# A change to a kernel

A Trainium2 kernel in raw Bass. Each change is traced through the code before it is run; then its result is given, and at the end why.

## The inputs

From the reference program:

~~~python
D_MODEL = 1024
BATCH = 1
SEQ = 256
DEPTH = 2
DEC_BATCH = 8
DEC_SEQ = 1
PAST_LEN = 1024
PAGE_SIZE = 128
HEAD_DIM = 128
ROPE_THETA = 500000.0
EPS = 1e-6
QBLK = 128
NEG = -1e30
N_EVEN = (DEPTH + 1) // 2
N_ODD = DEPTH // 2
A_HEADS = 4
A_QK_DIM = HEAD_DIM // 2
A_WIDTH = A_HEADS * HEAD_DIM
B_HEADS = 4
B_WIDTH = B_HEADS * HEAD_DIM
IDX_HEADS = 4
IDX_DIM = 64
IDX_TOPK = 256
C_HEADS = 4
C_WIDTH = C_HEADS * HEAD_DIM
CMP_BLK = 32
CMP_STRIDE = 16
CMP_HIDDEN = 256
SEL_BLK = 64
N_SEL = 16
C_WINDOW = 512
FORCE_BONUS = 1e4
D_PAIRS = ((128, 1), (512, 4), (2048, 16))
D_HEADS = 4
D_WIDTH = D_HEADS * HEAD_DIM
EVEN_SPLITS = (A_WIDTH, A_WIDTH, A_WIDTH, A_WIDTH, B_WIDTH, HEAD_DIM, HEAD_DIM, B_WIDTH, IDX_HEADS * IDX_DIM, IDX_DIM, IDX_HEADS)
E_EVEN = sum(EVEN_SPLITS)
ODD_SPLITS = (C_WIDTH, HEAD_DIM, HEAD_DIM, HEAD_DIM, HEAD_DIM, HEAD_DIM, HEAD_DIM, 3 * C_HEADS, C_WIDTH) + (D_WIDTH,) * (3 * len(D_PAIRS)) + (D_WIDTH,)
E_ODD = sum(ODD_SPLITS)
~~~

The reference program's inputs, by name, type and shape:

~~~text
x_prompt: float32 [1, 256, 1024]
x_sample: float32 [8, 1, 1024]
cache_a_k: float32 [1, 80, 128, 4, 2, 64]
cache_a_v: float32 [1, 80, 128, 4, 128]
cache_b_k: float32 [1, 80, 128, 128]
cache_b_v: float32 [1, 80, 128, 128]
cache_b_idx: float32 [1, 80, 128, 64]
cache_c_cmp_k: float32 [1, 80, 128, 128]
cache_c_cmp_v: float32 [1, 80, 128, 128]
cache_c_sel_k: float32 [1, 80, 128, 128]
cache_c_sel_v: float32 [1, 80, 128, 128]
state_c_win_k: float32 [1, 8, 512, 128]
state_c_win_v: float32 [1, 8, 512, 128]
state_d_k0: float32 [1, 8, 128, 4, 128]
state_d_v0: float32 [1, 8, 128, 4, 128]
state_d_k1: float32 [1, 8, 512, 4, 128]
state_d_v1: float32 [1, 8, 512, 4, 128]
state_d_k2: float32 [1, 8, 1024, 4, 128]
state_d_v2: float32 [1, 8, 1024, 4, 128]
page_table: int32 [8, 8]
pre_norm: float32 [2, 1024]
post_norm: float32 [2, 1024]
w_in_even: float32 [1, 1024, 3652]
w_out_even: float32 [1, 1024, 1024]
diff_lambda: float32 [1, 4, 64]
w_in_odd: float32 [1, 1024, 6924]
w_out_odd: float32 [1, 1024, 1024]
cmp_pos: float32 [1, 2, 32, 128]
cmp_w1: float32 [1, 2, 32, 128, 256]
cmp_w2: float32 [1, 2, 256, 128]
~~~

## The kernel

This version passes the check below. Parts that the changes do not touch are left out, as marked.

~~~python
import math
from contextlib import ExitStack
import numpy as np
import concourse.bass as bass
from concourse import mybir
F32 = mybir.dt.float32
I32 = mybir.dt.int32
ALU = mybir.AluOpType
ACT = mybir.ActivationFunctionType
AX = mybir.AxisListType
D = 1024
KT = D // 128
HD = 128
H = 4
NB = 8
# ... lines 16 to 45 left out
    at = 0
# ... lines 47 to 58 left out
        at, n = CONST[name]
# ... lines 60 to 114 left out
    at = 1804
    for g in range(3):
        for kind in "qk":
# ... lines 118 to 134 left out
TILES = dict(idx=8, b=8, c=8, w=4)
PER_VALUES = dict(b=2, c=2, w=4)
# ... lines 137 to 154 left out
def even_order():
# ... lines 156 to 158 left out
    def product():
        b, half = products.pop(0)
        return [("score_a", b, half)] + ([("bcast", b + 1)] if half and 0 < b < NB - 1 else [])
    lead = {gap: product() for gap in range(6, 16)}
    inside = {0: ("turn_x", 0, 1), 1: ("turn_x", 0, 2)}
    gaps = {0: [("xn", 0, 1), ("index",)],
            1: [("decode_rows", 0, 0), ("lam",), ("pos",)],
            2: [("cache", 0, 0), ("cache", 0, 1)],
            3: [("cache", 0, 2), ("cache", 0, 3), ("query", "idx"), ("queries_turn", "a")],
            4: [("bcast", 0), ("bcast", 1), ("own", "idx"), ("cache", 0, 4), keys[0], ("cache", 0, 5)],
# ... lines 169 to 212 left out
    values = [("a_values", b, half) for b in range(NB) for half in range(2)]
    for b in range(NB):
# ... lines 215 to 302 left out
        at = self.made % self.banks
        assert at + k <= self.banks
        self.made += k
        self.filling = self.view[:, at * 512:(at + k) * 512]
        return max(0, self.made - self.banks)
    def arrive(self, k=1):
        at = self.read % self.banks
# ... lines 310 to 312 left out
def ap(view, *dims, at=0):
    return bass.AP(view.tensor, view.offset + at, [list(view.ap[0])] + [list(d) for d in dims])
def build(nc, ins, outs):
    ctx = ExitStack()
    with ctx:
# ... lines 318 to 320 left out
        def sem(name):
            if name not in sems:
                sems[name] = ctx.enter_context(nc.semaphore(name))
            return sems[name]
# ... lines 325 to 336 left out
        NW = sb("NW", [128, D])
        PD = sb("PD", [128, 2048])
        QD = sb("QD", [128, NB, 32])
        KN = sb("KN", [128, 8])
        QB = sb("QB", [128, H, 8])
# ... lines 342 to 345 left out
        kcT = KC[:, 0:512].rearrange("p (b c) -> p b c", b=NB)
        VC = KC[0:64, 512:1536].rearrange("p (b d) -> p b d", b=NB)
# ... lines 348 to 351 left out
        KTs = NW[:, :].rearrange("p (a b) -> p a b", a=4)
        SRC = SA[0:32, 128:192]
        kept_blocks = PD[0:8, 1024:2048]
        NWP = flat[0:8, 2048:3072]
        wT = C("normw")
        SM = sb("SM", [128, 2, 768])
        SRA = SM[:, :, :].rearrange("p a c -> p (a c)")[0:64, 0:1040]
        HR = [SM[:, 0, 0:512], PD[:, 0:512]]
# ... lines 360 to 365 stand in the diff
        kcTp = sb("kcTp", [128, 16])
        VCp = sb("VCp", [16, HD])
        posT = sb("posT", [128, 64])
        W2 = sb("W2", [128, 2, 2, HD])
        bias1 = sb("bias1", [128, 2, 2])
# ... lines 371 to 378 left out
        table = sb("table", [8, NB], I32)
        tablef = sb("tablef", [8, NB])
        index = sb("index", [128, NB], I32)
        index2 = sb("index2", [128, 2, NB], I32)
        psum = ctx.enter_context(nc.psum_tensor("psum", [128, 8 * 512], F32))
        T = Ring(sem("T_full"), sem("T_free"), psum[:, 0:1024], 2)
        S = Ring(sem("S_full"), sem("S_free"), psum[:, 1024:2048], 2)
        P = Ring(sem("P_full"), sem("P_free"), psum[:, 2048:3072], 2)
        O = Ring(sem("O_full"), sem("O_free"), psum[:, 3072:3584], 1)
        DB = Ring(sem("D_full"), sem("D_free"), psum[:, 3584:4096], 1)
        own_bank = dict(idx=DB, b=DB, c=O, w=O)
# ... lines 390 to 422 left out
        def weights(name, parts, at=None):
# ... lines 424 to 460 left out
        def rows_of(event):
# ... lines 462 to 466 left out
            if kind == "keys" and a[1] < TILES[a[0]]:
                half, j = a[1] // 4, a[1] // 2 % 2
                if a[0] == "idx":
                    return [(f"idxk{half}", halves(ins["cache_b_idx"], half, range(NB), 256))]
# ... lines 471 to 527 left out
        def count(s, by=1):
            level[s.name] = level.get(s.name, 0) + by
            latest[:] = [s, level[s.name]]
            return level[s.name]
# ... lines 532 to 551 left out
        sc = HD ** -0.5
        for h in range(H):
# ... lines 554 to 683 left out
        def _(pe):
            mm = nc.tensor.matmul
            turned, used = {}, [0]
            def tr(out, in_):
                n = in_.shape[0]
                return nc.tensor.transpose(out, in_, C("ident", n)[:, 0:n])
# ... lines 690 to 696 left out
            def pos():
                pe.wait_ge(sem("extra_in"), 48)
                pe.wait_ge(T.free, T.claim())
                tr(T.filling[:, 0:64], posr).then_inc(T.full, 1)
# ... lines 701 to 723 left out
            def open_rows(l, i, t):
# ... lines 725 to 728 left out
                for k in range(KT // 2):
                    mm(P.filling[:, 0:n], xT[:, k, t * 128:(t + 1) * 128], w[:, k * n:(k + 1) * n],
                       start=k == 0, stop=False)
                begun["rows"] = KT // 2
            def prompt_rows(t, w, n):
# ... lines 734 to 738 left out
                for k in range(first, KT):
                    last = mm(out[:, 0:n], xT[:, k, t * 128:(t + 1) * 128], w[:, k * n:(k + 1) * n],
                              start=k == 0, stop=k == KT - 1)
                last.then_inc(P.full, 1)
            def decode_rows_of(w, n):
# ... lines 744 to 746 left out
                for k in range(KT):
                    for g in range(4):
                        last = mm(out[32 * g:32 * g + 8, 0:q], xTs[:, k, :], w[:, k * n + g * q:k * n + (g + 1) * q],
# ... lines 750 to 767 left out
            def cache(kv, b):
# ... lines 769 to 771 left out
                for rq in range(2):
                    pe.wait_ge(T.free, T.claim())
                    tp = T.filling
                    for j in range(4):
                        c = b % 2 * 1024 + (rq * 4 + j) * 128
                        last = tr(tp[:, j * 128:(j + 1) * 128], slot[:, c:c + 128])
# ... lines 778 to 781 left out
            def compress(kv, r):
# ... lines 783 to 793 left out
                for h in range(2):
                    last = mm(out[:, h * 512:(h + 1) * 512],
# ... lines 796 to 804 left out
            def second(kv, j):
# ... lines 806 to 809 left out
                for b in range(4 * j, 4 * j + 4):
                    for h in range(2):
                        last = mm(out[0:NC_S, (b % 4) * HD:(b % 4 + 1) * HD],
# ... lines 813 to 815 left out
            def kc_turn():
                pe.wait_ge(sem("kc_roped"), due("pe", "kc_roped"))
                for half in range(2):
                    pe.wait_ge(T.free, T.claim())
                    tp = T.filling
                    for j in range(4):
                        b = half * 4 + j
                        last = tr(tp[:, j * 128:j * 128 + NC_S], kc_rows[0:NC_S, b * HD:(b + 1) * HD])
                    last.then_inc(T.full, 1)
            def do_prep(l, k):
# ... lines 826 to 830 left out
                for j, (t, _, c, w) in enumerate(p["blocks"]):
                    last = tr(tp[0:w, j * 128:(j + 1) * 128], zt[l][t][:, c:c + w])
                last.then_inc(T.full, 1)
                turned["prep", p["n"]] = T.made
            def scores(n):
# ... lines 836 to 842 left out
                for c, q, k in u["scores"]:
                    last = mm(out[:, c:c + k.shape[-1]], q, k, start=True, stop=True)
# ... lines 845 to 850 left out
            def probs(n):
# ... lines 852 to 855 left out
                for i0 in range(0, len(blocks), 4):
                    pe.wait_ge(T.free, T.claim())
                    tp = T.filling
                    for j, (m, k) in enumerate(blocks[i0:i0 + 4]):
                        c = m * u["nk"] + k * u["kw"]
                        last = tr(tp[0:u["kw"], j * 128:(j + 1) * 128], SM[:, n % 2, c:c + u["kw"]])
# ... lines 862 to 864 left out
            def output(n):
# ... lines 866 to 871 left out
                for m in range(u["pmaps"]):
                    for k in range(u["kt"]):
                        i = m * u["kt"] + k
                        last = mm(out[:, m * HD:(m + 1) * HD], PT[0:u["kw"], i * 128:(i + 1) * 128],
# ... lines 876 to 878 left out
            def index_turn():
# ... lines 880 to 882 left out
                for j in (0, 1):
                    pe.wait_ge(T.free, T.claim())
                    tp = T.filling
                    for i in range(4):
                        h, t = 2 * j + i // 2, i % 2
                        last = tr(tp[0:64, i * 128:(i + 1) * 128], z[t][:, ZE["qi"] + 64 * h:ZE["qi"] + 64 * h + 64])
# ... lines 889 to 891 left out
                for t in (0, 1):
                    last = tr(tp[0:64, t * 128:(t + 1) * 128], z[t][:, ZE["ki"]:ZE["ki"] + 64])
                last.then_inc(T.full, 1)
                turned["index"] = T.made
            def index_scores():
                pe.wait_ge(T.free, turned["index"])
                for t in (0, 1):
                    nk = 128 * (t + 1)
                    for j in (0, 1):
                        pe.wait_ge(S.free, S.claim())
                        out = S.filling
                        for i in (0, 1):
                            last = mm(out[:, i * nk:(i + 1) * nk],
# ... lines 905 to 908 left out
            query_of = dict(idx=(ZE["qi"], 64, ZE["ki"], "qi"), b=(ZE["qb"], HD, ZE["kb"], "kb"),
                            c=(ZO["qc"], HD, None, "qc"))
            key_of = dict(c="ksel", w="kwin")
            value_of = dict(b=(0, ZE["vb"], 2), c=(1, ZO["vsel"], 1), w=(1, ZO["vwin"], 2))
            def query(kind):
                q, w, k, name = query_of[kind]
                zs = zt[1 if kind == "c" else 0][2]
                roped(name, 2)
# ... lines 917 to 923 stand in the diff
                turned["query"] = T.made
                turned["key", kind] = T.made
            def key(kind):
                roped(key_of[kind], 2)
                k = ZO[key_of[kind]]
                pe.wait_ge(T.free, T.claim())
                tp = T.filling
                tr(tp[0:HD, 0:8], zt[1][2][0:8, k:k + HD]).then_inc(T.full, 1)
                turned["key", kind] = T.made
            def own(kind):
                w = 64 if kind == "idx" else HD
# ... lines 935 to 937 left out
                for b in range(NB):
                    g = 32 * (b % 4)
                    last = mm(bank.filling[g:g + 32, 0:8], QD[0:w, b, :], KN[0:w, :], start=b < 4, stop=b >= 4)
                last.then_inc(bank.full, 1)
                mark(("own_used", kind), bank.full, bank.made)
            def head_weights():
                pe.wait_ge(O.free, O.claim())
                mm(O.filling[:, 0:4], C("e128", 8), zt[0][2][0:8, ZE["wi"]:ZE["wi"] + 4], start=True, stop=True)\
                    .then_inc(O.full, 1)
            def keys(kind, s):
                w = 64 if kind == "idx" else HD
                if s >= 1:
                    half, j, pair = (s - 1) // 4, (s - 1) // 2 % 2, (s - 1) % 2
                    if (s - 1) % 4 == 0:
                        pe.wait_ge(DB.free, DB.claim())
                        if kind == "c":
                            if half == 0:
                                pe.wait_ge(sem("block_mask"), 1)
# ... lines 956 to 962 stand in the diff
                        last.then_inc(DB.full, 1)
                        mark(("keys_used", kind, s - 1), DB.full, DB.made)
                    else:
                        last.then_inc(sem("keys_used"), 1)
                        used[0] += 1
                        mark(("keys_used", kind, s - 1), sem("keys_used"), used[0])
                if s < TILES[kind]:
                    half, j, pair = s // 4, s // 2 % 2, s % 2
                    name = f"idxk{half}" if kind == "idx" else f"{kind}k{half}_{j}"
# ... lines 972 to 983 stand in the diff
                        release(name, T.full, T.made)
            def index_sum(part):
                pe.wait_ge(sem("relu_rows"), 1)
                pe.wait_ge(DB.free, DB.claim())
                n = 512 if part < 2 else 1
                mm(DB.filling[0:8, 0:n], small[:, 16:24], IR[:, part * 512:part * 512 + n],
                   start=True, stop=True).then_inc(DB.full, 1)
            def own_mask():
                pe.wait_ge(sem("kept"), 1)
                pe.wait_ge(O.free, O.claim())
                mm(O.filling[:, 0:1], C("e128", 8), small[0:8, 50:51], start=True, stop=True).then_inc(O.full, 1)
            def mask_keys(half):
                pe.wait_ge(sem("kept"), 1)
                pe.wait_ge(O.free, O.claim())
                mm(O.filling[:, :], C("e128", 8), kept_keys[:, half * 512:(half + 1) * 512],
                   start=True, stop=True).then_inc(O.full, 1)
            def dec_new_T(rows, n):
                pe.wait_ge(T.free, T.claim())
                tp = T.filling
                for g in range(n):
                    last = tr(tp[0:8, g * rows:(g + 1) * rows], PN[0:rows, g, :])
                last.then_inc(T.full, 1)
            def turn(kind):
                sr = SR[0] if kind == "b" else SR[1]
                pe.wait_ge(sem("dec_probs"), due("pe", "dec_probs"))
                for r in range(TILES[kind]):
# ... lines 1010 to 1012 left out
                    last = tr(tp[:, r % 4 * 128:r % 4 * 128 + 128], sr[:, r * 128:(r + 1) * 128])
# ... lines 1014 to 1017 left out
            def values(kind, s):
                tiles, per = TILES[kind], PER_VALUES[kind]
                l, v, i = value_of[kind]
                if s == 0:
# ... lines 1022 to 1024 left out
                    mm(DB.filling[0:32, 0:HD], PNT[0:8, 0, 0:32], zt[l][2][0:8, v:v + HD], start=True, stop=False)
# ... lines 1026 to 1029 left out
                for b in range(per * s, per * s + per):
                    for r in range(tiles):
                        c = ((b % per) * tiles + r) * HD
                        g = 32 * (r % 4)
                        last = mm(out[g:g + 32, 0:HD], PD[:, r * 256 + b * 32:r * 256 + b * 32 + 32],
                                  slot[:, c:c + HD], start=b == 0 and 0 < r < 4,
                                  stop=b == NB - 1 and r >= tiles - 4)
                if b == NB - 1:
# ... lines 1038 to 1043 left out
            def spread(kind):
                pe.wait_ge(sem("dec_head"), due("pe", "dec_head"))
                pe.wait_ge(O.free, O.claim())
                mm(O.filling[0:8, :], C("bm32"), HR[0 if kind in "ab" else 1], start=True, stop=True).then_inc(O.full, 1)
            def queries_turn(g):
# ... lines 1049 to 1052 left out
                for h in range(H):
                    last = tr(T.filling[:, h * 8:h * 8 + 8], z[0:8, q + 128 * h:q + 128 * h + 128])
                last.then_inc(T.full, 1)
                turned["queries"], turned["group"] = T.made, g
            def on_all_rows(bank, b):
                pe.wait_ge(T.free, turned["queries"])
                pe.wait_ge(bank.free, bank.claim())
                for h in range(H):
                    last = tr(bank.filling[:, h * 128:(h + 1) * 128], ap(QB[:, h, b:b + 1], [0, 128]))
# ... lines 1062 to 1065 left out
            def own_a():
                pe.wait_ge(sem("own_a"), 1)
                pe.wait_ge(DB.free, DB.claim())
                mm(DB.filling[0:64, 0:8], C("e64", 8), small[0:8, 32:40], start=True, stop=True).then_inc(DB.full, 1)
            def a_scores(half):
                pe.wait_ge(sem("scored"), n_products)
                pe.wait_ge(DB.free, DB.claim())
                for j in range(4):
                    r = half * 4 + j
                    last = tr(DB.filling[0:64, j * 128:(j + 1) * 128], SA[:, r * 64:(r + 1) * 64])
                last.then_inc(DB.full, 1)
            def a_turn():
# ... lines 1078 to 1080 left out
                for r in range(ROWS):
                    last = tr(tp[:, r * 64:(r + 1) * 64], SRA[:, r * 128:(r + 1) * 128])
                last.then_inc(T.full, 1)
                dec_new_T(64, 1)
            def a_values(b, half):
                if b + half == 0:
                    pe.wait_ge(sem("pd_pairs"), 1)
                    pe.wait_ge(S.free, S.claim(2))
                    mm(S.filling[0:32, 0:512], PNT[0:8, 1, 0:32], zt[0][2][0:8, ZE["va"]:ZE["va"] + 512],
# ... lines 1090 to 1093 left out
                for j in range(4):
                    r, g = half * 4 + j, 32 * j
                    last = mm(S.filling[g:g + 32, 0:512], PD[:, r * 256 + b * 32:r * 256 + b * 32 + 32],
                              slot[:, j * 512:(j + 1) * 512], start=b + half == 0 and j > 0,
                              stop=b == NB - 1 and half == 1)
                if b == NB - 1 and half == 1:
# ... lines 1100 to 1104 left out
            def fold_in():
# ... lines 1106 to 1108 left out
                for j in range(4):
                    c = ZO["kcr"] if j < 2 else ZO["vcr"]
                    last = tr(tp[:, j * 128:(j + 1) * 128], zt[1][j % 2][:, c:c + 128])
                last.then_inc(T.full, 1)
                turned["fold"] = T.made
            def fold(kv, half):
# ... lines 1115 to 1117 left out
                for r in range(16 * half, 16 * half + 16):
# ... lines 1119 to 1124 left out
                    last = mm(out[g:g + NC_P, 0:CH], ap(QK[:, 5, at:at + 1], [CS, NC_P]),
# ... lines 1126 to 1131 left out
            def hidden(kv):
# ... lines 1133 to 1135 left out
                for h in range(2):
                    last = mm(out[:, h * 16:h * 16 + NC_P], PT[:, 512 + h * 128:512 + (h + 1) * 128],
                              C("fold")[:, 0:NC_P], start=True, stop=True)
                last.then_inc(T.full, 1)
            def second_prompt(kv):
                pe.wait_ge(sem("gelu"), due("pe", "gelu"))
                pe.wait_ge(O.free, O.claim())
                for h in range(2):
                    last = mm(O.filling[0:NC_P, 0:HD], BM[:, h * 16:h * 16 + NC_P], W2[:, kv, h, :],
                              start=h == 0, stop=h == 1)
                last.then_inc(O.full, 1)
            def key_prompt():
                pe.wait_ge(sem("kcp_roped"), 1)
                pe.wait_ge(T.free, T.claim())
                tr(T.filling[:, 0:NC_P], BM[0:NC_P, 128:256]).then_inc(T.full, 1)
                turned["key_prompt"] = T.made
            def cmp_scores():
# ... lines 1153 to 1155 left out
                for b in range(NB):
                    last = mm(out[0:32, 0:NC_S], QD[:, b, :], kcT[:, b, 0:NC_S], start=b == 0, stop=b == NB - 1)
                last.then_inc(DB.full, 1)
            def cmp_turn():
                pe.wait_ge(sem("dec_probs"), due("pe", "dec_probs"))
                pe.wait_ge(T.free, T.claim())
                tr(T.filling[0:NC_S, 0:32], SRC[:, 0:NC_S]).then_inc(T.full, 1)
            def cmp_values():
                pe.wait_ge(sem("imp_in"), 1)
                pe.wait_ge(O.free, O.claim())
                mm(O.filling[0:8, 0:NSEL], small[0:NC_S, 24:32], C("overlap", NC_S), start=True, stop=True)\
# ... lines 1167 to 1170 left out
                for b in range(NB):
                    g = 32 * (b % 4)
                    last = mm(out[g:g + 32, 0:HD], PD[0:NC_S, b * 32:b * 32 + 32], VC[0:NC_S, b, :],
                              start=b < 4, stop=b >= NB - 4)
# ... lines 1175 to 1178 left out
            def d_scores():
                pe.wait_ge(sem("own_d"), 1)
                pe.wait_ge(O.free, O.claim())
                mm(O.filling[0:32, 0:12], C("e32", 8), small[0:8, 32:44], start=True, stop=True).then_inc(O.full, 1)
# ... lines 1183 to 1231 left out
        def _(eng):
            act = nc.scalar.activation
            copy = nc.scalar.copy
# ... lines 1235 to 1238 left out
            act(stat[:, 43:44], stat[:, 42:43], ACT.Sqrt).then_inc(sem("act_chain"), 1)
            eng.wait_ge(sem("act_chain"), count(sem("act_chain")))
            def t_copy(dst, src):
                copy(dst, src).then_inc(T.free, 1)
                eng.wait_ge(T.free, count(T.free))
# ... lines 1244 to 1261 left out
            def to_xT(t, weight=None):
                n = TOK[t][1]
                for half in range(2):
                    tp = t_arrive()
                    if weight is not None:
                        for j in range(4):
                            k = half * 4 + j
                            signal = T.free if j == 3 else sem("act_chain")
# ... lines 1270 to 1277 left out
                    t_copy(dst, ap(tp[:, 0:1], [128, 4], [1, n]))
# ... lines 1279 to 1283 left out
            def set_end(kv):
                copy(ap(rowsT[:, 512:513], [PLANE, 16]), posT[:, kv * CB + 16:kv * CB + 32])\
                    .then_inc(sem("act_chain"), 1)
                eng.wait_ge(sem("act_chain"), count(sem("act_chain")))
            def pos():
                tp = t_arrive()
                t_copy(posT[:, :], tp[:, 0:64])
# ... lines 1291 to 1299 left out
            def copy_z(l, i, t):
# ... lines 1301 to 1312 left out
                if at:
                    signal = sem("act_chain") if w else P.free
# ... lines 1315 to 1329 left out
            def quarters(z, n, signal):
                q = n // 4
                for g in range(4):
                    s = signal if g == 3 else sem("act_chain")
                    copy(z[0:8, g * q:(g + 1) * q], P.reading[32 * g:32 * g + 8, 0:q]).then_inc(s, 1)
# ... lines 1335 to 1348 left out
            def gate(l, i):
# ... lines 1350 to 1352 left out
                quarters(z[:, c:c + n], n, sem("act_chain"))
                if level.get("gate_tanh_s"):
                    eng.wait_ge(sem("gate_used"), level["gate_tanh_s"])
                for g in range(at // 128, 4):
                    s = sem("gate_tanh_s") if g == 3 else sem("act_chain")
                    act(GS[:, g * 128 - at:g * 128 - at + 128], P.reading[32 * g:32 * g + 8, 0:128], ACT.Tanh, scale=0.5)\
# ... lines 1359 to 1388 left out
            def cache(kv, b):
                for rq in range(2):
                    tp = t_arrive()
                    t_copy(ap(rowsT[:, rq * 4 * PLANE + b * 64:rq * 4 * PLANE + b * 64 + 1],
                              [PLANE, 4], [8 * PLANE, 2], [1, 64]),
                           ap(tp[:, 0:1], [128, 4], [1, 2], [2, 64]))
            def compress(kv, r):
                if r == CB - 1:
                    eng.wait_ge(*marks["upper_done", kv])
                    copy(ap(rowsT[:, 511:512], [PLANE, 16]), posT[:, kv * CB:kv * CB + 16]).then_inc(sem("tail_set"), 1)
                    eng.wait_ge(sem("tail_set"), count(sem("tail_set")))
            def hidden_copy(kv, hp, step, n, out, free, banks):
                for h in range(2):
                    signal, by = (free, banks) if h else (sem("act_chain"), 1)
# ... lines 1403 to 1406 left out
            def hid_out(kv):
                eng.wait_ge(P.full, P.arrive(2))
                hp = P.reading
                copy(bias1[:, kv, :], ap(hp[:, 511:512], [512, 2])).then_inc(sem("act_chain"), 1)
                eng.wait_ge(sem("act_chain"), count(sem("act_chain")))
# ... lines 1412 to 1419 left out
            def kc_turn():
                for half in range(2):
                    tp = t_arrive()
                    t_copy(kcT[:, half * 4:half * 4 + 4, 0:NC_S], ap(tp[:, 0:1], [128, 4], [1, NC_S]))
            def do_prep(l, k):
# ... lines 1425 to 1431 left out
                t_copy(QK[0:p["rows"], p["slot"], 0:w], tp[0:p["rows"], 0:w])
            def scores(n):
# ... lines 1434 to 1436 left out
                for m in range(u["maps"]):
                    x = SM[:, n % 2, m * nk:(m + 1) * nk]
                    signal = sem("act_chain")
# ... lines 1440 to 1444 left out
            def probs(n):
                u = units[n]
                blocks = u["pmaps"] * u["kt"]
                for i0 in range(0, blocks, 4):
# ... lines 1449 to 1452 left out
                    t_copy(PT[0:u["kw"], i0 * 128:(i0 + k) * 128], tp[0:u["kw"], 0:k * 128])
            def index_turn():
                for j in range(3):
                    tp = t_arrive()
                    w = 512 if j < 2 else 256
                    t_copy(QK[0:64, 3 + j, 0:w], tp[0:64, 0:w])
            def query(kind):
                w = 64 if kind == "idx" else HD
                tp = t_arrive()
                if asked:
                    eng.wait_ge(*marks["keys_used", asked[-1], TILES[asked[-1]] - 1])
                    eng.wait_ge(*marks["own_used", asked[-1]])
                asked.append("w" if kind == "c" else kind)
# ... lines 1466 to 1471 stand in the diff
                tp = t_arrive()
                if kind == "w":
# ... lines 1474 to 1486 stand in the diff
                    accum_out=stat[0:rows, 21:22]).then_inc(sem("dec_exp"), 1)
                eng.wait_ge(sem("dec_exp"), count(sem("dec_exp")))
            def soft(kind):
                dec_exp(128, TILES[kind] * 128 + 1, SR[0] if kind == "b" else SR[1])
            def dec_new(rows, n, s):
                tp = t_arrive()
                t_copy(PNT[:, 0:n, 0:rows], ap(tp[0:8, 0:1], [rows, n], [1, rows]))
                eng.sem_inc(sem(s), 1)
                count(sem(s))
            def turn(kind):
                eng.wait_ge(sem("pd_zero"), due("act", "pd_zero"))
                for r in range(0, TILES[kind], 4):
                    tp = t_arrive()
                    for j in (0, 1):
                        signal = T.free if j else sem("act_chain")
                        copy(ap(PD[:, r * 256 + 144 * j:r * 256 + 144 * j + 1], [256, 4], [36, 4], [1, H]),
                             ap(tp[:, 16 * j:16 * j + 1], [128, 4], [36, 4], [1, H])).then_inc(signal, 1)
                        eng.wait_ge(signal, count(signal))
            def turn_new(kind):
                tp = t_arrive()
                for j in (0, 1):
                    signal = T.free if j else sem("act_chain")
                    copy(ap(PNT[:, 0, 16 * j:16 * j + 1], [4, 4], [1, H]), ap(tp[0:8, 16 * j:16 * j + 1], [36, 4], [1, H]))\
# ... lines 1510 to 1513 left out
            def queries_turn(g):
# ... lines 1515 to 1517 left out
                t_copy(QB[:, :, :], ap(tp[:, 0:1], [8, H], [1, 8]))
            def bcast(b):
# ... lines 1520 to 1522 left out
                t_copy(queries[b % 2], tp[:, :])
# ... lines 1524 to 1527 left out
            def a_turn():
                tp = t_arrive()
                t_copy(SA[:, :], tp[:, :])
# ... lines 1531 to 1536 left out
            def fold_in():
                tp = t_arrive()
                eng.wait_ge(*marks["qk", kb[1]])
                t_copy(QK[:, 5, :], tp[:, :])
            def hidden(kv):
# ... lines 1542 to 1544 left out
                for h in range(2):
                    x = BM[:, 32 + 16 * h:32 + 16 * h + NC_P]
                    signal = sem("gelu_tanh") if h else sem("act_chain")
                    act(x, x, ACT.Tanh, scale=GELU_C).then_inc(signal, 1)
                    eng.wait_ge(signal, count(signal))
            def key_prompt():
                tp = t_arrive()
                t_copy(kcTp[:, 0:NC_P], tp[:, 0:NC_P])
            def cmp_scores():
                dec_exp(32, NC_S, SRC)
            def cmp_turn():
                tp = t_arrive()
                eng.wait_ge(sem("pd_zero"), due("act", "pd_zero"))
                copy(ap(PD[0:NC_S, 0:1], [36, NB], [1, H]), ap(tp[0:NC_S, 0:1], [4, NB], [1, H]))\
                    .then_inc(sem("act_chain"), 1)
                eng.wait_ge(sem("act_chain"), count(sem("act_chain")))
                t_copy(SA[0:NC_S, 96:128], tp[0:NC_S, 0:32])
# ... lines 1562 to 1567 left out
            def d_turn():
                tp = t_arrive()
                eng.wait_ge(sem("pd_zero"), due("act", "pd_zero"))
                for g in range(3):
                    n = DN[g]
                    signal = T.free if g == 2 else sem("act_chain")
                    copy(ap(PD[0:n, g * 256:g * 256 + 1], [36, NB], [1, H]),
                         ap(tp[0:n, g * 32:g * 32 + 1], [4, NB], [1, H])).then_inc(signal, 1)
# ... lines 1576 to 1589 left out
        def _(eng):
            V = nc.vector
            tt, ts, stt = V.tensor_tensor, V.tensor_scalar, V.scalar_tensor_tensor
            mul, add, sub = ALU.mult, ALU.add, ALU.subtract
            step = sem("dve_chain")
            def wait_own(s, by=1):
                eng.wait_ge(s, count(s, by))
# ... lines 1597 to 1632 left out
            def norm(t, layer=None):
# ... lines 1634 to 1646 left out
                V.reciprocal(r, x).then_inc(step, 1)
# ... lines 1648 to 1667 left out
            def norm_y(l, t):
# ... lines 1669 to 1677 left out
                stt(Y[t][0:n], Y[t][0:n], r, NW[0:n, :], mul, mul).then_inc(step, 1)
# ... lines 1679 to 1684 left out
            def table_rows():
                eng.wait_ge(sem("const_in"), 16)
                V.tensor_copy(ap(RT[0:8, 128:129], [2, 64], [1, 2]), ap(C("e64", 8)[:, 0:1], [1, 64], [0, 2]))\
# ... lines 1688 to 1690 left out
                V.tensor_copy(tablef[:, :], table[:, :]).then_inc(sem("table_ready"), 1)
                wait_own(sem("table_ready"))
            def do_index():
# ... lines 1694 to 1697 left out
                V.tensor_copy(index[:, :], at).then_inc(sem("index"), 1)
# ... lines 1699 to 1702 left out
            def do_lam():
                eng.wait_ge(sem("extra_in"), 48)
                for j in range(2):
                    V.tensor_tensor_reduce(out=RT[:, 128:192], in0=lamr[:, j * 128:j * 128 + 64],
# ... lines 1707 to 1719 left out
            def after_copy(l, i, t):
# ... lines 1721 to 1727 left out
                    wait_own(step)
                    stt(g, copied[l, i, t][0][0:n, at:at + w], stat[0:n, 49 + t:50 + t], g, mul, mul)\
                        .then_inc(sem("gated"), 1)
                    wait_own(sem("gated"))
                for name, heads, stride, half in ROPED[l].get(i, ()):
                    eng.wait_ge(*marks["z", l, i, t])
# ... lines 1734 to 1739 stand in the diff
                    eng.wait_ge(sem("gl_tanh"), due("dve", "gl_tanh"))
                    g = z[:, ZO["gl"]:ZO["gl"] + 12]
                    ts(g, g, 1.0, 0.5, add, mul).then_inc(step, 1)
                    wait_own(step)
            def gated(l, i):
# ... lines 1745 to 1748 left out
                ts(GS[:, 0:w], GS[:, 0:w], 1.0, 0.5, add, mul).then_inc(step, 1)
                wait_own(step)
                tt(g, g, GS[:, 0:w], mul).then_inc(sem("gate_used"), 1)
# ... lines 1752 to 1758 left out
            def scores(n):
# ... lines 1760 to 1766 left out
                for m in range(u["maps"]):
# ... lines 1768 to 1771 left out
                    V.tensor_tensor_reduce(out=out, in0=scored, in1=u["mask"], scale=-u["scale"], scalar=BIG,
# ... lines 1773 to 1775 left out
            def combine(n):
# ... lines 1777 to 1780 left out
                V.reciprocal(stat[:, 16:18], den).then_inc(step, 1)
# ... lines 1782 to 1788 left out
            def output(n):
# ... lines 1790 to 1794 left out
                if kind == "a":
                    V.tensor_copy(z[:, ZE["qa"] + 128 * h:ZE["qa"] + 128 * h + 128], o[:, 0:128]).then_inc(O.free, 1)
# ... lines 1797 to 1799 left out
                V.reciprocal(r, den).then_inc(step, 1)
# ... lines 1801 to 1846 left out
            def take_largest(x, n, w8):
                for _ in range(n):
                    V.max(w8, x).then_inc(step, 1)
                    wait_own(step)
                    V.match_replace(x, w8, x, -BIG).then_inc(step, 1)
# ... lines 1852 to 1871 left out
            def own(kind):
                dst = small[:, 9:10] if kind == "idx" else small[:, 8:9]
                bank = own_bank[kind]
                eng.wait_ge(bank.full, bank.arrive())
                V.tensor_tensor_reduce(out=small[:, 0:8], in0=bank.reading[:, 0:8], in1=C("bm128"), scale=1.0,
                                       scalar=0.0, op0=mul, op1=add, accum_out=dst).then_inc(bank.free, 1)
                wait_own(bank.free)
            def head_weights():
                eng.wait_ge(O.full, O.arrive())
                V.tensor_tensor_reduce(out=small[:, 0:4], in0=O.reading[:, 0:4], in1=C("hm32"), scale=1.0,
# ... lines 1882 to 1885 left out
            def keys(kind, s):
# ... lines 1887 to 1891 left out
                if kind == "idx":
# ... lines 1893 to 1899 left out
                else:
                    sr = SR[0] if kind == "b" else SR[1]
                    ts(sr[:, half * 512:(half + 1) * 512], o[:, :], -(HD ** -0.5), None, mul)\
                        .then_inc(DB.free, 1)
                    wait_own(DB.free)
            def index_sum(part):
                n = 512 if part < 2 else 1
                eng.wait_ge(DB.full, DB.arrive())
                V.tensor_copy(work[:, part * 512:part * 512 + n], DB.reading[0:8, 0:n]).then_inc(DB.free, 1)
# ... lines 1909 to 1913 left out
            def mask_keys(half):
                eng.wait_ge(O.full, O.arrive())
                x = SR[0][:, half * 512:(half + 1) * 512]
                stt(x, O.reading[:, :], -(HD ** -0.5), x, mul, add).then_inc(O.free, 1)
                wait_own(O.free)
            def dec_soft(rows, n, scale, k, o, x):
# ... lines 1920 to 1922 left out
                V.tensor_reduce(stat[0:rows, 20:21], x[0:rows, 0:n], AX.X, ALU.min).then_inc(sem("dec_scaled"), 1)
                wait_own(sem("dec_scaled"))
                eng.wait_ge(sem("dec_exp"), due("dve", "dec_exp"))
                V.reciprocal(stat[0:rows, 22:23], stat[0:rows, 21:22]).then_inc(step, 1)
# ... lines 1927 to 1933 left out
            def zero_pd():
                V.memset(PD[:, :], 0.0).then_inc(sem("pd_zero"), 1)
# ... lines 1936 to 1947 left out
            def head_rows(l, wide, bank, banks=1):
# ... lines 1949 to 1951 left out
                tt(ap(HR[l][:, 0:1], [128, H], [1, 128]), src, hm, mul).then_inc(bank.free, banks)
# ... lines 1953 to 1958 left out
            def spread(kind):
# ... lines 1960 to 1962 left out
                if kind == "a":
                    V.tensor_copy(z[:, ZE["qa"]:ZE["qa"] + 512], o).then_inc(O.free, 1)
# ... lines 1965 to 1984 left out
            def score_a(b, half):
# ... lines 1986 to 1993 left out
                V.tensor_reduce(ap(SA[:, half * 256 + b * 8:half * 256 + b * 8 + 1], [64, 4], [1, 8]),
                                ap(slot[:, 0:1], [512, 4], [64, 8], [1, 64]), AX.X, add).then_inc(sem("scored"), 1)
                wait_own(sem("scored"))
            def new_a():
                zs = zt[0][2]
                for m in (0, 1):
                    tt(RT[0:8, 0:256], zs[0:8, ZE["qa"] + 256 * m:ZE["qa"] + 256 * m + 256],
                       zs[0:8, ZE["ka"] + 256 * m:ZE["ka"] + 256 * m + 256], mul).then_inc(step, 1)
                    wait_own(step)
                    signal = sem("own_a") if m else step
                    V.tensor_reduce(small[0:8, 32 + 4 * m:36 + 4 * m], ap(RT[0:8, 0:1], [64, 4], [1, 64]), AX.X, add)\
                        .then_inc(signal, 1)
                    wait_own(signal)
            def own_a():
                eng.wait_ge(DB.full, DB.arrive())
                V.tensor_tensor_reduce(out=small[0:64, 0:8], in0=DB.reading[0:64, 0:8], in1=C("hm64", 64), scale=1.0,
                                       scalar=0.0, op0=mul, op1=add, accum_out=small[0:64, 11:12]).then_inc(DB.free, 1)
                wait_own(DB.free)
            def a_scores(half):
# ... lines 2013 to 2023 left out
                V.memset(PD[:, :], 0.0).then_inc(step, 1)
                wait_own(step)
            def a_turn():
                eng.wait_ge(sem("pair_in"), 1)
                tt(ap(PD[:, 0:1], [256, ROWS], [36, NB], [1, H]), ap(SA[:, 0:1], [64, ROWS], [8, NB], [2, H]),
                   ap(SA[:, 1:2], [64, ROWS], [8, NB], [2, H]), add).then_inc(step, 1)
# ... lines 2030 to 2033 left out
            def a_values(b, half):
                if b == NB - 1 and half:
                    head_rows(0, True, S, 2)
            def a_norm(t):
                n = TOK[t][1]
                o, r = zt[0][t][0:n, ZE["qa"]:ZE["qa"] + 512], stat[0:n, 24 + 4 * t:28 + 4 * t]
                for h in range(H):
                    oh = o[:, 128 * h:128 * h + 128]
                    V.tensor_tensor_reduce(out=RT[0:n, 0:128], in0=oh, in1=oh, scale=1.0, scalar=0.0, op0=mul, op1=add,
                                           accum_out=r[:, h:h + 1]).then_inc(step, 1)
                    wait_own(step)
                ts(r, r, 1.0 / HD, EPS, mul, add).then_inc(sem("a_squares"), 1)
                wait_own(sem("a_squares"))
                eng.wait_ge(sem("a_rms"), due("dve", "a_rms"))
                V.reciprocal(r, stat[0:n, 44:48]).then_inc(step, 1)
# ... lines 2049 to 2051 left out
                oh = ap(o[:, 0:1], [128, H], [1, 128])
                tt(oh, oh, ap(r[:, 0:1], [1, H], [0, 128]), mul).then_inc(step, 1)
# ... lines 2054 to 2070 left out
            def y_weight(l, c, t):
# ... lines 2072 to 2074 left out
                tt(Y[t][:, half], pp[:, :], NW[:, half], mul).then_inc(sem("y_weighted"), 1)
# ... lines 2076 to 2083 left out
            def second(kv, j):
# ... lines 2085 to 2087 left out
                src = ap(o[0:NC_S, 0:1], [HD, 4], [1, HD]) if kv else o[0:NC_S, :]
                V.tensor_copy(dst, src).then_inc(O.free, 1)
                wait_own(O.free)
                if (kv, j) == (0, 1):
                    rope_of(kc_rows[0:NC_S, 0:1], NB, HD, 16, C("ropec", NC_S))
                    eng.sem_inc(sem("kc_roped"), 1)
            def fold(kv, half):
                eng.wait_ge(O.full, O.arrive())
                o = O.reading
                part = PT[:, 512:512 + CH]
                if half == 0:
                    V.tensor_copy(part, o[:, 0:CH]).then_inc(O.free, 1)
# ... lines 2100 to 2108 left out
            def second_prompt(kv):
                eng.wait_ge(O.full, O.arrive())
                dst = VCp[0:NC_P, :] if kv else BM[0:NC_P, 128:256]
                V.tensor_copy(dst, O.reading[0:NC_P, 0:128]).then_inc(O.free, 1)
                wait_own(O.free)
                if kv == 0:
                    rope_of(BM[0:NC_P, 128:129], 1, HD, 16, C("ropecp", NC_P))
# ... lines 2116 to 2126 left out
            def sum_d(g, j):
                slot, n = slot_of(f"dk{g}_{j}"), DN[g]
                V.tensor_reduce(SA[0:n, g * 32 + 16 * j:g * 32 + 16 * j + 16],
                                ap(slot[0:n, 0:1], [128, 16], [1, 128]), AX.X, add).then_inc(sem("scored"), 1)
                wait_own(sem("scored"))
            def cmp_scores():
                eng.wait_ge(DB.full, DB.arrive())
                ts(SRC[:, 0:NC_S], DB.reading[0:32, 0:NC_S], -(HD ** -0.5), None, mul).then_inc(DB.free, 1)
                wait_own(DB.free)
                dec_soft(32, NC_S, HD ** -0.5, 0, None, SRC)
# ... lines 2137 to 2139 left out
            def cmp_turn():
                eng.wait_ge(sem("imp_T"), 1)
                V.tensor_reduce(small[0:NC_S, 24:32], ap(SA[0:NC_S, 96:97], [4, NB], [1, H]), AX.X, add)\
                    .then_inc(sem("imp_in"), 1)
                wait_own(sem("imp_in"))
            def cmp_values():
# ... lines 2146 to 2153 left out
                V.tensor_copy(ap(kept_blocks[:, 0:1], [128, ROWS], [8, 16], [1, 8]),
                              ap(imp[:, 0:1], [0, ROWS], [1, 16], [0, 8])).then_inc(sem("block_mask"), 1)
                wait_own(sem("block_mask"))
            def own_d():
                for g in range(3):
                    q, k = ZO[f"qd{g}"], ZO[f"kd{g}"]
                    for c in (0, 256):
# ... lines 2161 to 2164 left out
                        V.tensor_reduce(small[0:8, at:at + 2], ap(RT[0:8, 0:1], [128, 2], [1, 128]), AX.X, add)\
# ... lines 2166 to 2168 left out
            def d_scores():
                eng.wait_ge(O.full, O.arrive())
                tt(ap(small[0:32, 0:1], [4, 3], [1, H]), ap(O.reading[0:32, 0:1], [4, 3], [1, H]),
                   ap(C("hm32", 32)[:, 0:1], [0, 3], [1, H]), mul).then_inc(O.free, 1)
                wait_own(O.free)
                V.tensor_reduce(small[0:32, 12:15], ap(small[0:32, 0:1], [4, 3], [1, H]), AX.X, add).then_inc(step, 1)
                wait_own(step)
                V.memset(SR[1][0:32, 0:384], BIG).then_inc(step, 1)
# ... lines 2177 to 2179 left out
                for g in range(3):
                    signal = DB.free if g == 2 else step
                    ts(SR[1][0:32, g * 128:g * 128 + DN[g]], s[0:32, g * 128:g * 128 + DN[g]], -(HD ** -0.5),
                       None, mul).then_inc(signal, 1)
                    wait_own(signal)
                dec_soft(32, 387, HD ** -0.5, 3, small[0:32, 12:15], SR[1])
                ts(SR[1][0:32, 0:387], SR[1][0:32, 0:387], stat[0:32, 22:23], None, mul).then_inc(step, 1)
                wait_own(step)
                dec_new(32, [384, 385, 386], C("bm32", 32), SR[1])
                zero_pd()
            def d_new_values():
                head_rows(1, True, DB)
            V.memset(stat[:, :], 0.0).then_inc(sem("stat_zero"), 1)
            wait_own(sem("stat_zero"))
# ... lines 2194 to 2199 stand in the diff
                          top_prompt=top_prompt, top_mask=top_mask, top=top, kept=kept, own=own,
                          head_weights=head_weights, keys=keys, index_sum=index_sum, own_mask=own_mask,
                          mask_keys=mask_keys, soft=soft, zero=zero, values=values, spread=spread, score_a=score_a, new_a=new_a, own_a=own_a,
                          a_scores=a_scores, a_turn=a_turn, a_values=a_values, a_norm=a_norm, mixed=mixed,
                          out_rows=out_rows, mix=mix, gelu=gelu, second=second, fold=fold, hidden=hidden,
# ... lines 2205 to 2210 left out
        def _(sp):
# ... lines 2212 to 2215 left out
            for name, queue, parts in items:
                if queue == "sp":
                    stream(sp, name, parts)
                if name == "win0_0":
# ... lines 2220 to 2222 left out
                    sp.dma_start(table[:, :], bass.AP(page.tensor, page.offset, [[1, NPG], [NPG, NB]]),
# ... lines 2224 to 2235 left out
                if name == "wout0_0":
                    sp.wait_ge(*marks["keys_used", "b", TILES["b"] - 1])
                    load_norm(NW[:, :], "post_norm", 0, "post_in")
# ... lines 2239 to 2245 left out
                if name == "wout1_1":
                    sp.wait_ge(*marks["keys_used", "w", TILES["w"] - 1])
                    load_norm(NW[:, :], "post_norm", 1, "post_in")
# ... lines 2249 to 2279 left out
def out_shapes():
    seq, dec = 256, NB
    o = [("y_prompt", (1, seq, D)), ("y_sample", (dec, 1, D))]
    for tag, n, t in (("p_", 1, seq), ("s_", dec, 1)):
        even = [("a_k", (1, n, t, H, 2, 64)), ("a_v", (1, n, t, H, HD)), ("b_k", (1, n, t, HD)),
                ("b_v", (1, n, t, HD)), ("b_idx", (1, n, t, 64))]
        o += [(tag + a, s) for a, s in even]
    def odd(tag, n, t, win, ds):
        r = [(tag + a, (1, n, t, HD)) for a in ("c_cmp_k", "c_cmp_v", "c_sel_k", "c_sel_v")]
        r += [(tag + a, (1, n, win, HD)) for a in ("c_win_k", "c_win_v")]
        for g, w in enumerate(ds):
            r += [(tag + f"d_{kv}{g}", (1, n, w, H, HD)) for kv in "kv"]
# ... lines 2292 to 2317 left out
~~~

## The check

Each version is built for the chip and then run in the instruction-level simulator with its race detector on. The run must end, and the outputs must be finite and agree with the reference within bounds. A version can fail by a data race, a semaphore race, a deadlock, NaN or inf, wrong values, a read of memory that it has not written, or a refusal by the build. The simulator fills memory that was never written with NaN and refuses most reads of bytes that still belong to an earlier tile.

## Change 1, to the kernel above

~~~diff
--- before.py
+++ after.py
@@ -360,6 +360,7 @@
         HS = PD[0:8, 512:1024]
         kept_keys = SM[:, :, :].rearrange("p a c -> p (a c)")[0:8, 512:1536]
         PT = sb("PT", [128, 768])
+        QU = PT[:, 512:768].rearrange("p (b c) -> p b c", b=NB)
         GS = sb("GS", [8, 512])
         BM = sb("BM", [128, 384])
         masks = [BM[:, 0:128], BM[:, 128:384]]
@@ -917,7 +918,8 @@
                 pe.wait_ge(T.free, T.claim())
                 tp = T.filling
                 for h in range(H):
-                    last = tr(tp[0:w, h * 8:h * 8 + 8], zs[0:8, q + w * h:q + w * h + w])
+                    last = tr(tp[:, h * 8:h * 8 + 8], GS[:, h * 128:(h + 1) * 128] if kind == "idx" else
+                              zs[0:8, q + w * h:q + w * h + w])
                 if k is not None:
                     last = tr(tp[0:w, 32:40], zs[0:8, k:k + w])
                 last.then_inc(T.full, 1)
@@ -956,7 +958,11 @@
                             mm(DB.filling[:, :], C("e128", 8), kept_blocks[:, half * 512:(half + 1) * 512],
                                start=True, stop=False)
                     pe.wait_ge(T.free, turned["keys", kind, s - 1])
-                    for q in range(4):
+                    for q, i in ((q, i) for q in range(4 if kind == "idx" else 0) for i in range(2)):
+                        last = mm(DB.filling[32 * q:32 * q + 32, pair * 256 + i * 128:pair * 256 + i * 128 + 128],
+                                  (QD, QU)[i][:, 4 * j + q, :], NW[:, q * 128:(q + 1) * 128],
+                                  start=j + pair + i == 0, stop=j + pair + i == 3)
+                    for q in range(0 if kind == "idx" else 4):
                         last = mm(DB.filling[32 * q:32 * q + 32, pair * 256:pair * 256 + 256], QD[0:w, 4 * j + q, :],
                                   KTs[0:w, q, :], start=j + pair == 0 and kind != "c", stop=j + pair == 2)
                     if (s - 1) % 4 == 3:
@@ -972,12 +978,15 @@
                     per = NB if kind == "idx" else 4
                     pe.wait_ge(*arrival[name])
                     slot = slot_of(name)
-                    for two in range(2):
+                    for two in range(1 if kind == "idx" else 2):
                         pe.wait_ge(T.free, T.claim())
                         tp = T.filling
                         for i in range(4):
-                            c = ((4 * j + 2 * two + i // 2) % per * 4 + 2 * pair + i % 2) * w
-                            last = tr(tp[0:w, i * 128:(i + 1) * 128], slot[:, c:c + w])
+                            if kind == "idx":
+                                c = ((4 * j + i) * 4 + 2 * pair) * w
+                            else:
+                                c = ((4 * j + 2 * two + i // 2) % per * 4 + 2 * pair + i % 2) * w
+                            last = tr(tp[:, i * 128:(i + 1) * 128], slot[:, c:c + 128])
                         last.then_inc(T.full, 1)
                     turned["keys", kind, s] = T.made
                     if s % 4 == 3 or kind != "idx" and s % 2:
@@ -1466,6 +1475,10 @@
                 signal = T.free if kind == "c" else sem("act_chain")
                 copy(ap(QD[0:w, 0, 0:1], [36, NB], [1, H]), ap(tp[0:w, 0:1], [1, NB], [8, H])).then_inc(signal, 1)
                 eng.wait_ge(signal, count(signal))
+                if kind == "idx":
+                    copy(ap(QU[64:128, 0, 0:1], [36, NB], [1, H]), ap(tp[64:128, 0:1], [1, NB], [8, H]))\
+                        .then_inc(sem("act_chain"), 1)
+                    eng.wait_ge(sem("act_chain"), count(sem("act_chain")))
                 if kind != "c":
                     t_copy(KN[0:w, :], tp[0:w, 32:40])
             def key(kind):
@@ -1474,13 +1487,12 @@
                     eng.wait_ge(*marks["own_used", "c"])
                 t_copy(KN[:, :], tp[:, 0:8])
             def keys(kind, s):
-                w = 64 if kind == "idx" else HD
                 if s < TILES[kind]:
-                    for two in range(2):
+                    for two in range(1 if kind == "idx" else 2):
                         tp = t_arrive()
                         if two == 0 and s:
                             eng.wait_ge(*marks["keys_used", kind, s - 1])
-                        t_copy(NW[0:w, two * 512:(two + 1) * 512], tp[0:w, :])
+                        t_copy(NW[:, two * 512:(two + 1) * 512], tp[:, :])
             def dec_exp(rows, n, x):
                 eng.wait_ge(sem("dec_scaled"), due("act", "dec_scaled"))
                 act(x[0:rows, 0:n], x[0:rows, 0:n], ACT.Exp, scale=-1.0, bias=stat[0:rows, 20:21],
@@ -1734,6 +1746,10 @@
                     c = (ZE, ZO)[l][name]
                     tab = C("rope", n)[:, 48 * t:48 * t + 48]
                     rope_of(z[:, c:c + 1], heads, stride, half, tab[:, 0:16] if half == 8 else tab[:, 16:48])
+                    if (l, i, t) == (0, 0, 2):
+                        V.tensor_copy(ap(GS[:, 0:1], [128, H], [64, 2], [1, 64]), ap(z[:, c:c + 1], [64, H], [0, 2], [1, 64]))\
+                            .then_inc(step, 1)
+                        wait_own(step)
                     eng.sem_inc(sem("roped"), 1)
                     count(sem("roped"))
                 if (l, i) == (1, 2):
@@ -2194,6 +2210,8 @@
             V.memset(small[:, :], 0.0).then_inc(step, 1)
             wait_own(step)
             V.memset(QD[:, :, :], 0.0).then_inc(step, 1)
+            wait_own(step)
+            V.memset(QU[:, :, :], 0.0).then_inc(step, 1)
             wait_own(step)
             stages = dict(xn=xn, norm_y=norm_y, table=table_rows, index=do_index, lam=do_lam, rows=rows, decode_rows=decode_rows,
                           gated=gated, scores=scores, combine=combine, output=output, index_scores=index_scores,
~~~

### Trace

1. The hunks in order.
- H1: new view QU = PT[:, 512:768] as [128, 8, 32].
- H2: PE query: for "idx" the four transposes read GS[:, h*128:(h+1)*128] and write tp[:, h*8:h*8+8] over 128 partitions.
- H3: PE keys: for "idx" eight matmuls a step into DB, stationary QD or QU, moving NW[:, q*128:(q+1)*128], K = 128.
- H4: PE keys: one T bank a step for "idx", four transposes of 128 columns from slot.
- H5: ACT query: extra copy of tp[64:128] into QU[64:128], counted on act_chain.
- H6: ACT keys: one t_arrive a step for "idx", copy of all 128 partitions into NW.
- H7: DVE after_copy at (0, 0, 2): roped heads copied twice each into GS, before "roped" is incremented.
- H8: DVE start: memset of QU.

2. T ring counts. PE claims `range(1 if kind == "idx" else 2)` banks a step and ACT arrives with the same expression. For s = 0..7 that is 8 claims, 8 T.full increments, 8 t_copy increments of T.free. `turned["keys", kind, s] = T.made` follows the single claim, so `pe.wait_ge(T.free, turned["keys", kind, s - 1])` waits for the copy into NW. In query, T.free still comes from the last `t_copy(KN...)`, which follows the waited act_chain copy. Both sides agree, so no hang arises here.

3. Key transposes. Old column: ((batch)*4 + 2*pair + i%2)*64, that is 256 columns a batch, matching `range(NB), 256`. New: c = ((4j + i)*4 + 2*pair)*64. For s=0: c = 0, 256, 512, 768. For s=1 (pair 1): 128, 384, 640, 896. For s=3 (j=1, pair=1), i=3: (7*4+2)*64 = 1920, reading 1920:2048, the same end as the old last read (31*64 + 64 = 2048). Block i holds batch 4j+i, row 2*pair in partitions 0:64 and row 2*pair+1 in partitions 64:128. For the other kinds w = 128, so `slot[:, c:c + 128]` and `tp[:, ...]` equal the old operands.

4. Score matmuls. Old KTs[0:64, q, :] held 256 columns for batch 4j+q: row 2*pair, then row 2*pair+1. New NW[:, q*128:(q+1)*128] holds both rows stacked. With i=0 the stationary QD must be zero in partitions 64:128 and gives columns pair*256..+128; with i=1 QU must be zero in partitions 0:64 and gives the next 128. The output layout equals the old one. QD[64:128] is zeroed by `V.memset(QD[:, :, :], 0.0)` and the idx copy writes `QD[0:w` with w = 64. The printed gap 3 places ("query", "idx") early, and ACT's `asked` wait holds the next query's copy until `marks["keys_used", "idx", 7]`, so the upper half stays zero for all idx steps.

5. PSUM bits in DB. Per quadrant q in one half: (j0,p0,i0) has start, clears the bank's bits on that quadrant and writes columns 0:128. (0,0,1) writes 128:256, (0,1,0) 256:384, (0,1,1) 384:512, all with bits clear, so they overwrite. The four j=1 matmuls add on top. The Trainium skill, page "PSUM — Partial Sum Buffer", states that first_mm clears bits over the bank on the written quadrants only and that a later matmul overwrites where the bit is clear. `stop` falls only on j+pair+i == 3, the last matmul of each quadrant. Batch 4j+q has its columns at 4*(4j+q) of 32 by the stride 36, so j=0 and j=1 fill different partitions and add zeros elsewhere. `last` is set for idx by the first loop, for other kinds by the second. All matmuls use the full 128 rows, so no row tiles share the bank.

6. GS contents. Does H7 copy the index query? `c` is the offset of `name` in `ROPED[0][0]`. ROPED is left out. The pattern [64, H] fits qi in shape, and the condition fires for every name in that list, the last one remaining in GS. Gap 1 lists ("decode_rows", 0, 0) ahead of ("query", "idx") in gap 3, which is consistent with qi lying in chunk 0; the deciding table is not printed. Partitions: GS has 8, and z is paired with `C("rope", n)` for the decode tile t=2 of 8 rows. Destination h*128 + r*64 + e receives source h*64 + e, the last at 511. The transpose of [8,128] then gives the head's 64 values in partitions 0:64 and again in 64:128. A zero-step source on VectorE is a read that repeats, each destination named once.

7. Order of GS write and PE read. DVE runs `wait_own(step)` after the copy and only then `eng.sem_inc(sem("roped"), 1)`; PE runs `roped(name, 2)` before the transposes. The sequencer increment follows a wait on completion, so the read is ordered. The copy's source is the output of rope_of, which the existing sem_inc already requires to be complete.

8. Other users of GS. ACT `gate` writes GS with Tanh; DVE `gated` reads and rewrites it. Could gate overwrite GS while PE still transposes it? If the gate comes after query in the event order, ACT has passed `t_arrive()` in query, which follows T.full of those transposes, so it is ordered. If a gate fell between decode_rows (0,0) in gap 1 and query in gap 3, GS would be overwritten; the printed gaps 0 to 4 list no gate event, but where `gate` is called and the interleaved main order are left out. An earlier gate before chunk 0 of layer 0 has no rows to act on.

9. QU writers. The DVE memset at start is waited by `wait_own(step)`, before any stage, so it precedes "roped", the PE transposes, T.full and ACT's copy into QU[64:128]. ACT's pattern: b*36 + h, maximum 7*36 + 3 = 255, inside 256 columns; source tp[64:128] column b + 8h, all written by H2. Input and output both start at partition 64. PE reads QU after waiting on T.free for a later bank, which ACT increments after its act_chain wait on this copy.

10. QU aliasing PT[:, 512:768]. ACT `probs` writes `PT[0:u["kw"], i0*128:(i0+k)*128]`; with i0 = 4 this reaches column 512. That happens only for units with more than four blocks. With SEQ 256, kind a has one combined map of at most two key tiles (its output reads `o[:, 0:128]`), which is two blocks, columns 0:256; kind b has at most four, columns 0:512. The 768 width matches SM's 768 and the layer-1 users `fold` and `hidden`. The units table is left out, so a six-block unit inside the idx window is not shown. Layer-1 `fold` on DVE writes PT[:, 512:] after DVE has waited DB.full for the last idx half, which follows every matmul reading QU. No new SBUF is allocated.

11. NW reuse. ACT waits `marks["keys_used", kind, s - 1]` before overwriting NW[:, 0:512]; PE sets that mark on `last`, the final of the eight matmuls, which complete in program order by the Trainium skill, page "TensorE: Matmul & The Clock Gate". At s=0 the copy now also covers NW partitions 64:128; `wT = C("normw")` holds the pre-norm weights, and post_norm is loaded after the "b" mark.

12. Weighing. Ring counts, indices, PSUM bits and operand shapes close on printed lines. Two places rest on omitted tables: the name in ROPED[0][0], and a possible overlap of probs or gate with QU and GS. Neither shows a fault in the printed lines. The riskiest new access is PE's read of GS, closed by `wait_own(step)` ahead of `eng.sem_inc(sem("roped"), 1)`. The forecast is a pass.

Verdict before the run: it passes the check (chance of passing: 70 in 100).

### Result

The version passed the check. It also gave the right result on a Trainium2 chip.

## Why change 1 passed

A near version failed with a data race:

~~~text
PsumBankConflict: PSUM bank conflict (core 0): PE WRITE(psum) and the earlier PE WRITE(psum) both use PSUM bank 7, partitions 0-31, and nothing orders them: the earlier instruction is PE instruction #257 and engine PE is only synchronized with PE instructions through #207. PSUM collision: two Tensor Engine matmuls from different row tiles (stationary operands at SBUF partitions 0 and 64, tiling mode 64x32) write the same PSUM bank quadrant (partitions 0-31 and 0-31) without ordering. The PE array runs different row tiles of one tiling mode concurrently; on trn2 this is NRT error 1004 (PSUM_COLLISION) at 4 or more fp32 columns per matmul and silently wrong sums at 1-2 columns.
[cut]
~~~

From that version to this one:

~~~diff
--- before.py
+++ after.py
@@ -361,4 +361,5 @@
         kept_keys = SM[:, :, :].rearrange("p a c -> p (a c)")[0:8, 512:1536]
         PT = sb("PT", [128, 768])
+        QU = PT[:, 512:768].rearrange("p (b c) -> p b c", b=NB)
         GS = sb("GS", [8, 512])
         BM = sb("BM", [128, 384])
@@ -960,6 +961,6 @@
                     for q, i in ((q, i) for q in range(4 if kind == "idx" else 0) for i in range(2)):
                         last = mm(DB.filling[32 * q:32 * q + 32, pair * 256 + i * 128:pair * 256 + i * 128 + 128],
-                                  QD[64 * i:64 * i + 64, 4 * j + q, :], NW[64 * i:64 * i + 64, q * 128:(q + 1) * 128],
-                                  start=j + pair + i == 0, stop=j + pair == 2)
+                                  (QD, QU)[i][:, 4 * j + q, :], NW[:, q * 128:(q + 1) * 128],
+                                  start=j + pair + i == 0, stop=j + pair + i == 3)
                     for q in range(0 if kind == "idx" else 4):
                         last = mm(DB.filling[32 * q:32 * q + 32, pair * 256:pair * 256 + 256], QD[0:w, 4 * j + q, :],
@@ -1473,6 +1474,10 @@
                 asked.append("w" if kind == "c" else kind)
                 signal = T.free if kind == "c" else sem("act_chain")
-                copy(ap(QD[:, 0, 0:1], [36, NB], [1, H]), ap(tp[:, 0:1], [1, NB], [8, H])).then_inc(signal, 1)
+                copy(ap(QD[0:w, 0, 0:1], [36, NB], [1, H]), ap(tp[0:w, 0:1], [1, NB], [8, H])).then_inc(signal, 1)
                 eng.wait_ge(signal, count(signal))
+                if kind == "idx":
+                    copy(ap(QU[64:128, 0, 0:1], [36, NB], [1, H]), ap(tp[64:128, 0:1], [1, NB], [8, H]))\
+                        .then_inc(sem("act_chain"), 1)
+                    eng.wait_ge(sem("act_chain"), count(sem("act_chain")))
                 if kind != "c":
                     t_copy(KN[0:w, :], tp[0:w, 32:40])
@@ -2207,4 +2212,6 @@
             V.memset(QD[:, :, :], 0.0).then_inc(step, 1)
             wait_own(step)
+            V.memset(QU[:, :, :], 0.0).then_inc(step, 1)
+            wait_own(step)
             stages = dict(xn=xn, norm_y=norm_y, table=table_rows, index=do_index, lam=do_lam, rows=rows, decode_rows=decode_rows,
                           gated=gated, scores=scores, combine=combine, output=output, index_scores=index_scores,
~~~

The riskiest place is the pair of "idx" matmuls for i = 0 and i = 1. Both write `DB.filling[32 * q:32 * q + 32, ...]`, one quadrant of bank 7 (`psum[:, 3584:4096]`), with no wait between them.

The near version fed them `QD[64 * i:64 * i + 64, 4 * j + q, :]` and `NW[64 * i:64 * i + 64, ...]`, so the stationary operands started at partitions 0 and 64. Its message names this: different row tiles, mode 64x32, bank 7, partitions 0-31. The pair is likely i = 0 and i = 1 at q = 0. The Trainium skill, page "PSUM — Partial Sum Buffer", states the same rule: different row tiles of one tiling mode writing one bank and quadrant collide unless software orders them. The near version on a chip: not run.

This version uses `(QD, QU)[i][:, 4 * j + q, :]` with `NW[:, q * 128:(q + 1) * 128]`, all 128 rows from partition 0, so there is one row tile. Zeros pick the key row: the QD copy is limited to `QD[0:w`, and `V.memset(QU[:, :, :], 0.0)` leaves QU[0:64] zero under the copy into `QU[64:128`. The kernel before the change was protected because its "idx" matmuls read `QD[0:w` only, always from partition 0.

The trace in hindsight. Steps 4 and 5 decided it: the zero halves of QD and QU, and "All matmuls use the full 128 rows, so no row tiles share the bank", which closes the hazard the near version met. Step 12 named the read of GS as riskiest and did not name that hazard. Step 6 rested on the unprinted ROPED table, step 8 on the unprinted place of `gate`, step 10 on a guess at block counts in the unprinted units table, and step 4 on the partly printed order. The pass settles these: GS holds the index query, and neither `gate` nor `probs` disturbs GS or QU while they are in use.

To carry over. When a change stacks two K = 64 operands into the halves of 128 partitions, check the start partition of each matmul's operands against the PSUM bank and quadrant it writes: unordered matmuls of one tiling mode from partitions 0 and 64 into one quadrant collide. Where full-height zero-padded operands are used instead, find the memset and confirm that each later copy, up to the last matmul that relies on the zeros, leaves the padded half alone.
